# A change to a kernel

A Trainium2 kernel in Tile. Each change is traced through the code before it is run; then its result is given, and at the end why.

## The inputs

From the reference program:

~~~python
D_MODEL = 1024
BATCH = 1
SEQ = 256
DEPTH = 2
CTX_LEN = 256
GRID_W = 64
CONV_DIM = 512
CONV_WIDTH = 31
LRU_DIM = 512
LRU_BLOCKS = 8
LRU_CONV = 4
LRU_C = 8.0
GDN_HEADS = 4
GDN_HEAD_DIM = 128
GDN_DIM = GDN_HEADS * GDN_HEAD_DIM
GDN_CONV = 4
GDN_CHUNK = 64
ATT_HEADS = 8
ATT_KV_HEADS = 2
ATT_HEAD_DIM = 64
ATT_DIM = ATT_HEADS * ATT_HEAD_DIM
ATT_KV_DIM = ATT_KV_HEADS * ATT_HEAD_DIM
ATT_WINDOW = 128
ATT_BLOCK = 128
ROPE_BASE = 10000.0
N_BRANCH = 4
D_FF = 2816
LN_EPS = 1e-5
NORM_EPS = 1e-6
DEEPNORM_ALPHA = (2 * DEPTH) ** 0.25
DEEPNORM_BETA = (8 * DEPTH) ** -0.25
IN_WIDTHS = (CONV_DIM, CONV_DIM, LRU_DIM, LRU_DIM, 3 * GDN_DIM, GDN_DIM, 2 * GDN_HEADS, 2 * GDN_HEADS, ATT_DIM, ATT_KV_DIM, ATT_KV_DIM, N_BRANCH * D_MODEL)
IN_TOTAL = sum(IN_WIDTHS)
kernel_name = 'hybrid_conv_lru_deltanet_swa_flow_block'
_first_inputs = setup_inputs
_narrow_inputs = setup_inputs
~~~

The reference program's inputs, by name, type and shape:

~~~text
x: float32 [1, 256, 1024]
c: float32 [1, 1024]
ctx: float32 [1, 256, 1024]
c_ctx: float32 [1024]
ada_w: float32 [2, 1024, 9216]
ada_b: float32 [2, 9216]
norm_g: float32 [2, 3, 1024]
norm_b: float32 [2, 3, 1024]
ffn_w_in: float32 [2, 2, 1024, 5632]
ffn_w_out: float32 [2, 2, 2816, 1024]
w_in: float32 [2, 1024, 8976]
conv_w: float32 [2, 31, 512]
conv_b: float32 [2, 512]
conv_norm_g: float32 [2, 512]
conv_norm_b: float32 [2, 512]
lru_conv_w: float32 [2, 2, 4, 512]
lru_conv_b: float32 [2, 2, 512]
lru_w_r: float32 [2, 2, 8, 64, 64]
lru_b_r: float32 [2, 2, 512]
lru_w_i: float32 [2, 2, 8, 64, 64]
lru_b_i: float32 [2, 2, 512]
lru_lam: float32 [2, 2, 512]
gdn_conv_w: float32 [2, 2, 4, 1536]
gdn_a_log: float32 [2, 2, 4]
gdn_dt_bias: float32 [2, 2, 4]
gdn_norm_g: float32 [2, 128]
att_sink: float32 [2, 8]
proj_conv: float32 [2, 512, 1024]
proj_lru: float32 [2, 512, 1024]
proj_gdn: float32 [2, 512, 1024]
proj_att: float32 [2, 512, 1024]
w_out: float32 [2, 1024, 1024]
~~~

## The kernel

This version passes the check below. Parts that the changes do not touch are left out, as marked.

~~~python
import math
from contextlib import ExitStack, contextmanager, nullcontext
import numpy as np
import concourse.bacc as bacc
import concourse.bass as bass
import concourse.tile as tile
from concourse import mybir
from concourse._compat import with_exitstack
from concourse.bass_utils import run_bass_kernel_spmd
F32 = mybir.dt.float32
F32R = mybir.dt.float32r
BF16 = mybir.dt.bfloat16
AF = mybir.ActivationFunctionType
ALU = mybir.AluOpType
P = 128
D = 1024
KD = D // P
DEPTH = 2
D_FF = 2816
MF = D_FF // P
LN_EPS = 1e-5
# ... lines 22 to 28 stand in the diff
V_CW, V_CB, V_CG, V_CBB, V_LW, V_LB, V_BR, V_BI, V_LAM, V_GW, V_AL, V_DT, V_GN, V_SK, V_N = (
    0, 124, 128, 132, 136, 168, 176, 184, 192, 200, 296, 298, 300, 301, 309)
NEG = -1e30
N_CH = 16
LO = {"P": "P", "D": "DP", "X": "D"}
ORDER = (
    "PgegegegeggggggggggegeggcvggvggvggvggcggggggggzaaaaggzaaaaclggzaaaagzaaaaclgvvvvvvvvssssssssssssssssDmlmlmmmmmm",
    "PgegegegegggggggggcgegeggcvggvggvggvggcggggggggzggzggzaaaacgzaaaagvvvvvvvvssssssssssssssssDlmlmlmlmmmmm",
)
TAIL = (
    "noooocffcffccgfgfgfg",
    "noocffcffccgggg",
)
LOW = 20000
class Net:
    def __init__(self, ctx, tc, t, out):
        self.tc, self.nc, self.t, self.out = tc, tc.nc, t, out
        self.sb = ctx.enter_context(tc.tile_pool(name="sb", bufs=1))
        self.pp = ctx.enter_context(tc.tile_pool(name="pp", bufs=1, space=bass.MemoryType.PSUM))
        self.dr = ctx.enter_context(tc.tile_pool(name="dr", bufs=1, space=bass.MemoryType.DRAM))
        self.n_ck, self.lo = 0, "DDP"
    @contextmanager
    def later(self, n):
        p0 = self.tc.cur_priority
        self.tc.cur_priority = p0 + n
        yield
        self.tc.cur_priority = p0
    def dbg(self, name, ap):
        if DBG is not None:
            DBG(self.nc, name, ap)
    UNITS = {"T": 6, "G": 8, "M": 2, "C": 2}
    SLOTS = {"F": 5, "Y": 4, "B": 2}
    BANKS = {"pm": 3, "pg": 3, "px": 2}
    def unit(self, tag, dt=F32):
        return self.sb.tile([P, 512], dt, tag=tag, bufs=self.UNITS[tag], name=tag)
    def T(self, dt=F32):
        return self.unit("T", dt)
    def G(self, dt=F32):
        return self.unit("G", dt)
    def slot(self, tag, dt=F32, name=None):
        return self.sb.tile([P, 2048], dt, tag=tag, bufs=self.SLOTS[tag], name=name or tag)
    def F(self, dt=F32, name="F"):
        return self.slot("F", dt, name)
    def Y(self, dt=F32, name="Y"):
        return self.slot("Y", dt, name)
    def ps(self, tag="pm"):
        return self.pp.tile([P, 512], F32, tag=tag, bufs=self.BANKS[tag], name=tag)
    def small(self, n, name, bufs=4):
        return self.sb.tile([P, n], F32, tag="sm_" + name, bufs=bufs, name=name)
    def pair(self, src, tag, at=(None, None)):
# ... lines 79 to 81 left out
    def chunk(self, src, at=None, raw=None):
# ... lines 83 to 85 left out
        if raw is None:
            raw = self.sb.tile([P, 1024], F32, tag="wr", bufs=2, name="wr")
# ... lines 88 to 91 left out
        if at == "G":
            hi, lo = ([self.G(F32R) for _ in range(2)] for _ in range(2))
            parts = [(hi[k], lo[k], raw[:, k * 512:(k + 1) * 512]) for k in range(2)]
        else:
# ... lines 96 to 98 left out
            else:
                hi = self.sb.tile([P, 1024], F32R, tag="wh", bufs=3, name="wh")
                lo = self.sb.tile([P, 1024], F32R, tag="wl", bufs=3, name="wl")
# ... lines 102 to 110 left out
    def consts(self):
        nc, sb = self.nc, self.sb
        self.ident = sb.tile([P, P], F32, name="ident")
# ... lines 114 to 124 left out
        cb = self.sb.tile([P, 2, D], F32, tag="B", bufs=2, name="cb")
# ... lines 126 to 154 left out
    def gate_rows(self, l, j, w, streams):
        nc = self.nc
        g = self.sb.tile([P, 2, D], F32, tag="B", bufs=2, name="gate")
        i0 = (3 * j + 2) * KD
        ps = self.ps("px")
# ... lines 160 to 164 left out
        for s in streams:
            nc.sync.dma_start(g[:, s].rearrange("p (k c) -> p k c", k=KD),
                              scr[:, s].unsqueeze(0).to_broadcast([P, KD, P]))
        self.gate = g
    def norm_rows(self, l, j):
        nc = self.nc
        self.ng = []
        for n in ("norm_g", "norm_b"):
            r = self.sb.tile([P, D], F32, tag="R", bufs=2, name=n)
            nc.scalar.dma_start(r, self.t[n][l, j:j + 1].to_broadcast([P, D]))
            self.ng.append(r)
# ... lines 176 to 182 left out
    def stats(self, halves, name):
        nc = self.nc
        st = self.small(12, name + "s", 2)
        for i, h in enumerate(halves):
# ... lines 187 to 193 left out
    def norm(self, src, r, nm):
        o = []
        for h in src:
            n = self.T()
            self.nc.scalar.activation(n, h, AF.Identity, bias=nm, scale=r)
            o.append(n)
# ... lines 200 to 203 left out
    def centre(self, sums, halves, unit=None):
        nc = self.nc
        nm, ns = self.small(1, "nm"), self.small(1, "ns")
        nc.vector.tensor_scalar(ns, sums[:, 0:1], sums[:, 1:2], -1.0 / (32 * D), op0=ALU.add, op1=ALU.mult)
        nc.vector.tensor_scalar(nm, sums[:, 0:1], sums[:, 1:2], -1.0 / D, op0=ALU.add, op1=ALU.mult)
# ... lines 209 to 211 left out
        for h, x in enumerate(halves):
            nc.scalar.activation(junk[h], x, AF.Square, bias=ns, scale=1.0 / 32, accum_out=var[:, h:h + 1])
# ... lines 214 to 217 left out
    def normed(self, t, sums):
        nc = self.nc
        x = self.xh(t)
        nm, r, n = self.centre(sums, x)
        b = self.small(1, "nb")
        nc.vector.tensor_scalar(b, nm, r, None, op0=ALU.mult)
# ... lines 224 to 240 stand in the diff
                sh = mt[:, 3 * j * KD + i, s:s + 1]
                sc = mt[:, (3 * j + 1) * KD + i, s:s + 1]
                o, p = hf[:, k * P:(k + 1) * P], ps[:, k * P:(k + 1) * P]
                if k % 2:
                    nc.scalar.activation(o, p, AF.Identity, bias=sh, scale=sc)
                else:
                    nc.vector.tensor_scalar(o, p, sc, sh, op0=ALU.mult, op1=ALU.add)
            h3 = hf.rearrange("p (k c) -> p k c", k=4)
            self.split(hh[:, 4 * h:4 * h + 4, tok], hl[:, 4 * h:4 * h + 4, tok], h3)
    def first(self):
        nc = self.nc
        V = nc.vector
        row = self.slot("B", name="row")[:1]
        nc.sync.dma_start(row, self.t["cc"].rearrange("s d -> (s d)").unsqueeze(0))
        ones = self.small(P, "vn")
        V.memset(ones, 1.0)
        self.x = [self.Y(name="x") for _ in range(2)]
        wa = []
        def load_ada():
            k = len(wa)
            wa.append(self.slot("FY"[k % 2], name="wa").rearrange("p (a c) -> p a c", a=2))
            nc.sync.dma_start(wa[k], self.t["adaw"][0, k:k + KD + 1:KD].rearrange("a p c -> p a c"))
# ... lines 263 to 266 left out
        self.cb = self.sb.tile([P, 2, D], F32, tag="B", bufs=2, name="cb")
# ... lines 268 to 271 left out
        xn = []
        for s in range(2):
            mv = self.small(4, "bmv", 2)
            for e in range(2):
                st = self.small(12, "bs", 2)
                for h, x in enumerate(self.xh(2 * s + e)):
# ... lines 278 to 280 left out
            last = V.scalar_tensor_tensor(nm, mv[:, 0::2], -1.0, r, op0=ALU.mult, op1=ALU.mult)
            for e in range(2):
                xn.append([self.G(), self.G()])
                for h, x in enumerate(self.xh(2 * s + e)):
                    nc.scalar.activation(xn[-1][h], x, AF.Identity, bias=nm[:, e:e + 1], scale=r[:, e:e + 1])
        H = self.new_h()
        m, ab = self.modT[0], self.adab[:, 0]
        ws = []
        for k in range(KD):
            pair = slice(k, k + KD + 1, KD)
            if k < KD - 1:
                load_ada()
            w = wa[k]
            with self.tc.issue_after(last.ins) if k == 1 else nullcontext():
                for a in range(2):
                    for s in range(2):
                        acc = m[:, k + KD * a, s:s + 1]
                        if k > 3 and a and s:
                            j = self.sb.tile([P, D], F32, tag="R", bufs=2, name="prod")
# ... lines 300 to 310 left out
            ps = self.ps("pg")
# ... lines 312 to 314 left out
            for s in range(2):
                c = slice(256 * s, 256 * s + 256)
                sh, sc = m[:, k, s:s + 1], m[:, k + KD, s:s + 1]
                nc.scalar.activation(hf[:, c], ps[:, c], AF.Identity, bias=sh, scale=sc)
            self.split(H[0][:, k], H[1][:, k], hf, pool_lo=k > 2)
        return H, ws
    def new_h(self):
        return tuple(self.sb.tile([P, KD, 512], F32R, tag="H", bufs=2, name="h") for _ in range(2))
    def post_norm(self, t, sums):
        nc = self.nc
        x = self.xh(t)
        nm, r, u = self.centre(sums, x, self.ju)
        out = self.small(2, "sum")
        for h in range(2):
            c = slice(h * 512, (h + 1) * 512)
            u2 = self.unit("M")
            nc.vector.scalar_tensor_tensor(u2, x[h], nm, self.ng[0][:, c], op0=ALU.add, op1=ALU.mult)
            nc.vector.scalar_tensor_tensor(x[h], u2, r, self.ng[1][:, c], op0=ALU.mult, op1=ALU.add,
                                           accum_out=out[:, h:h + 1])
        return out
    def mm3(self, ps, w, x, first, last):
        (wh, wl), (xh, xl) = w, x
        nc = self.nc
        nc.tensor.matmul(ps, wh, xh, start=first, stop=False)
        nc.tensor.matmul(ps, wh, xl, start=False, stop=False)
        nc.tensor.matmul(ps, wl, xh, start=False, stop=last)
    def sub(self, w, k, n=P):
        return tuple(x[k] if isinstance(x, list) else x[:, k * n:(k + 1) * n] for x in w)
    def hidden(self, hid, i, pg, pu, c):
# ... lines 344 to 346 left out
        sg = self.G()
        nc.scalar.activation(sg[:, c], pg[:, c], AF.Silu)
        hf = self.G()
# ... lines 350 to 356 left out
    def up_mm(self, ps, w, H, g, k):
        self.mm3(ps[:, g], self.sub(w, k), (H[0][:, k, g], H[1][:, k, g]), k == 0, k == KD - 1)
    def ffn(self, l, f, j, tiles, H, fill, after, start=None):
        lat = len(tiles) == 2
        c = slice(256, 512) if lat else slice(0, 512)
        groups = [c] if lat or start else [slice(0, 256), slice(256, 512)]
        fill = list(fill)
        n_f = 0
        self.lo = "D" if lat else "DDP"
        self.ju = lambda: self.unit("C")
        chunk = self.chunk
        def two(src, at=(None, None)):
            if lat:
                return self.pair(src, "Y", at)
            return [chunk(src[a], at[a]) for a in range(2)]
        for fi, (m0, m1) in enumerate(F_SPLIT):
            hid = []
            m = m0
            if fi == 0:
                nh = 2 if start else 3
                at = ((None, None), (None, "F" if lat else "Y"), ("B" if lat else "Y", "F"))
# ... lines 378 to 383 stand in the diff
                            for i in range(nh):
                                for e in range(2):
                                    self.up_mm(pss[i][e], ws[i][e], H, g, k)
                        for i in range(nh):
                            self.hidden(hid, i, *pss[i], g)
                    else:
# ... lines 390 to 398 stand in the diff
                pg = [self.ps() for _ in range(2)]
                for e in range(2):
                    for k in range(KD):
                        self.up_mm(pg[e], w[e], H, c, k)
                if (m - m0) % 4 == 0:
                    hid.append((self.F(F32R), self.F(F32R)))
                self.hidden(hid, m - m0, *pg, c)
                if fill:
                    fill.pop(0)()
            if fi == 0:
                self.gate_rows(l, j, 0.5, (1,) if lat else (0, 1))
                self.norm_rows(l, j)
            n = (m1 - m0) // 2
            src = [[self.t["f2"][l, f, dh, i] for i in range(m0 // 2, m1 // 2)] for dh in range(2)]
            if fi < len(F_SPLIT) - 1:
                for dh in range(2):
                    ps = {t: self.ps("px" if t == 3 else "pm") for t in tiles}
                    ws = []
                    for i in range(n):
                        i0 = m0 // 2 + i
                        if i == n - 1 and not i % 2:
                            ws.append(chunk(src[dh][i]))
                        elif not i % 2:
                            ws += two(self.t["f2"][l, f, dh, i0:i0 + 2])
                        w = ws[i]
                        for t in tiles:
                            self.down_mm(ps[t], hid, t, n, i, w)
                        if fill and i % 2:
                            fill.pop(0)()
                    for t in tiles:
                        self.resid(t, dh, ps[t], ALPHA if fi == 0 else 1.0)
            else:
# ... lines 431 to 444 stand in the diff
        t1 = self.unit("M")
        nc.vector.tensor_mul(t1, ps, self.gate[:, 0 if t < 2 else 1, dh * 512:(dh + 1) * 512])
        if sums is not None:
            nc.vector.scalar_tensor_tensor(x, x, scale, t1, op0=ALU.mult, op1=ALU.add, accum_out=sums[:, dh:dh + 1])
        elif scale != 1.0:
            nc.vector.scalar_tensor_tensor(x, x, scale, t1, op0=ALU.mult, op1=ALU.add)
        elif dh == 0:
            nc.gpsimd.tensor_add(x, x, t1)
        else:
            nc.vector.tensor_add(x, x, t1)
    def z_mm(self, ps, w, H, c):
        for k in range(KD):
            self.mm3(ps[:, c], self.sub(w, k), (H[0][:, k, c], H[1][:, k, c]), k == 0, k == KD - 1)
    def z(self, l, i, H, c):
        if i in self.zw:
            return self.zw.pop(i)
        w = self.chunk(self.t["win"][l, i])
        ps = self.ps()
        self.z_mm(ps, w, H, c)
        return ps
    def z_head(self, l, H, idx):
        self.zw = {}
        ws = [self.chunk(self.t["win"][l, i], at="F" if n >= 3 else None) for n, i in enumerate(idx)]
# ... lines 468 to 475 stand in the diff
        if bias is None:
            nc.scalar.activation(acc, src, AF.Copy, scale=w(3))
        else:
            nc.scalar.activation(acc, src, AF.Identity, scale=w(3), bias=bias)
# ... lines 480 to 483 left out
    def softplus(self, z, n, u):
        nc = self.nc
        V = nc.vector
# ... lines 487 to 489 left out
        nc.scalar.activation(e, a, AF.Exp, scale=-1.0)
        V.tensor_scalar(r, e, 2.0, None, op0=ALU.add)
# ... lines 492 to 497 left out
        V.scalar_tensor_tensor(q, q, 1.0, e, op0=ALU.add, op1=ALU.mult)
        V.tensor_scalar(a, z, 0.0, None, op0=ALU.max)
        V.scalar_tensor_tensor(q, q, 2.0, a, op0=ALU.mult, op1=ALU.add)
        return q
    def gdn_conv(self, l, H, last, ty, cv):
# ... lines 503 to 505 left out
        for h in range(4):
            ps = self.z(l, (Z_GQ, Z_GK, Z_GV)[ty] + h, H, c)
            v = ps.rearrange("p (s t) -> p s t", s=2)[:, s0:]
            for d in range(2):
                src = v if d == 0 else v[:, :, ::-1]
                acc = self.G()
                a3 = acc.rearrange("p (s t) -> p s t", s=2)[:, s0:]
                o = V_GW + (d * 12 + ty * 4 + h) * 4
                self.conv4(a3, src, lambda j: self.vec[:, o + j:o + j + 1])
                th = self.G()
                nc.scalar.activation(th[:, c], acc[:, c], AF.Tanh, scale=0.5)
                dst = cv[d].rearrange("p (n h t) -> p n h t", n=N_CH, h=4)[:, 8 * s0:, h]
                nc.vector.scalar_tensor_tensor(
                    dst, th[:, c].rearrange("p (n t) -> p n t", t=32), 1.0,
                    acc[:, c].rearrange("p (n t) -> p n t", t=32), op0=ALU.add, op1=ALU.mult)
            yield
    def gdn_scalars(self, l, H):
        nc = self.nc
        V = nc.vector
        raw, hi, lo = self.G()[:, :P], self.G(F32R)[:, :P], self.G(F32R)[:, :P]
        nc.scalar.dma_start(raw, self.t["wab"][l])
        self.split(hi, lo, raw)
        ps = self.ps("pg")
        for k in range(KD):
            self.mm3(ps[:16], self.sub((hi, lo), k, 16), (H[0][:, k], H[1][:, k]), k == 0, k == KD - 1)
        zt = self.G()
        nc.scalar.copy(zt[:16], ps[:16])
        pt = self.ps("pg")
        for i in range(4):
            nc.tensor.transpose(pt[:, i * 16:(i + 1) * 16], zt[:16, i * P:(i + 1) * P], self.ident[:16, :16])
# ... lines 536 to 541 left out
            pd = self.ps("pg")
# ... lines 543 to 552 left out
        A = ab[:, :, 0, :]
# ... lines 554 to 562 left out
        be = self.small(32, "beta", 1)
        b3 = be.rearrange("p (d n) -> p d n", d=2)
        nc.scalar.activation(b3, ab[:, :, 1, :], AF.Tanh, scale=0.5)
        V.tensor_scalar(be, be, 0.5, 0.5, op0=ALU.mult, op1=ALU.add)
        pg = self.ps("pg")
# ... lines 568 to 594 left out
        pr = self.ps("pg")
# ... lines 596 to 606 left out
        ps = self.ps("pg")
# ... lines 608 to 613 left out
    def gdn_keys(self, q, k, dec, q0):
        nc = self.nc
        V = nc.vector
# ... lines 617 to 622 left out
        for g, d in order:
            pk = self.transposed(k[d], g)
            kr = self.G()
# ... lines 626 to 628 left out
            if 4 * g >= q0:
                todo.append((1, self.transposed(q[d], g)))
# ... lines 631 to 651 left out
        A = []
        for g, d in order:
            pk = self.ps("pg")
            for i, c in enumerate(self.chunks(k[d], g)):
                nc.tensor.matmul(pk[:, i * P:(i + 1) * P], c, c, start=True, stop=True)
            a = self.G()
# ... lines 658 to 668 left out
        for n in ("egc", "ik", "kst"):
            V.tensor_mul(self.gcst("h_" + n).rearrange("p (n h) -> p n h", h=4),
                         gs[n].unsqueeze(2).to_broadcast([P, 32, 4]),
                         self.gcst("hm").unsqueeze(1).to_broadcast([P, 32, 4]))
        blk = self.Y(name="blk")[:, :1024]
        for d in range(2):
            for h in range(4):
                nc.sync.dma_start(blk[d * 64 + h:(d + 1) * 64:4],
                                  self.ascr[d].rearrange("(h s) (n k c) -> h k n s c", h=4, n=N_CH, k=4)[h, h])
        b3 = blk.rearrange("p (s c) -> p s c", s=32)
        for s in range(1, 31):
            tmp = self.unit("M")
            t3 = tmp[:, :s * (31 - s)].rearrange("p (e c) -> p e c", e=s)
            V.tensor_mul(t3, b3[:, s:s + 1, s + 1:].to_broadcast([P, s, 31 - s]),
                         b3[:, :s, s:s + 1].to_broadcast([P, s, 31 - s]))
            V.tensor_add(b3[:, :s, s + 1:], b3[:, :s, s + 1:], t3)
            if s % 6 == 0:
                yield
        V.memset(blk[:, ::33], 1.0)
        nc.sync.dma_start(self.rscr, blk)
        for g, d in order:
            if 4 * g < q0:
                continue
            pq = self.ps("pg")
            for i, (a, b) in enumerate(zip(self.chunks(k[d], g), self.chunks(q[d], g))):
# ... lines 694 to 698 left out
    def gdn_scan(self, last):
        nc = self.nc
        V = nc.vector
        gs = self.gs
        q0 = 8 if last else 0
        tbl = lambda m, d, n: self.gcst(m).rearrange("p (n h) -> p n h", h=4)[:, d * N_CH + n]
        wk = self.F(name="wk")
        rx = self.F(name="rx")
# ... lines 707 to 711 left out
        S = lambda d, e: wk[:, (2 * d + e % 2) * 512:(2 * d + e % 2 + 1) * 512]
        def load(j):
            w = self.F(name="gt").rearrange("p (d e c) -> p d e c", d=2, e=4)
            ae = o = None
            if 2 * j >= q0:
                nc.sync.dma_start(w[:, :, :3], self.gsp[j])
                ae, o = self.G(), self.G()
# ... lines 719 to 721 left out
            pw, pu = self.ps("pg"), self.ps("pg")
            for d in dirs:
                m = rx[:, 1024 + (j % 2) * 512 + d * 256:1024 + (j % 2) * 512 + (d + 1) * 256]
                for i in range(2):
                    n = 2 * j + i
                    c, z = slice(i * P, (i + 1) * P), slice((2 * d + i) * P, (2 * d + i + 1) * P)
                    r = rx[:, d * 512 + n * 32:d * 512 + (n + 1) * 32].unsqueeze(1).to_broadcast([P, 4, 32])
                    for o_, t_ in ((w[:, d, 3, c], "h_egc"), (m[:, c], "h_ik")):
                        nc.gpsimd.tensor_mul(o_.rearrange("p (h t) -> p h t", h=4), r,
                                             tbl(t_, d, n).unsqueeze(2).to_broadcast([P, 4, 32]))
# ... lines 732 to 734 left out
            for d in dirs:
                V.tensor_mul(w[:, d, 1].rearrange("p (i c) -> p i c", i=2),
                             pu[:, d * 256:(d + 1) * 256].rearrange("p (i c) -> p i c", i=2),
                             col(gs["bp"], d, 2 * j, 2).unsqueeze(2).to_broadcast([P, 2, P]))
            return w, ae, o
        nxt = load(0)
        for n in range(N_CH):
# ... lines 742 to 746 left out
            if n:
                pa = self.ps("pg")
                for d in dirs:
                    for h in range(4):
                        hs = slice(32 * h, 32 * h + 32)
                        nc.tensor.matmul(pa[hs, d * P:(d + 1) * P], w[:, d, 3, i * P + 32 * h:i * P + 32 * h + 32],
                                         S(d, n)[:, h * P:(h + 1) * P], start=True, stop=True)
                for d in dirs:
                    vn[d] = self.small(P, "vn", 4)
                    V.scalar_tensor_tensor(vn[d], pa[:, d * P:(d + 1) * P], col(gs["nbp"], d, n), w[:, d, 1, c],
                                           op0=ALU.mult, op1=ALU.add)
            if n < N_CH - 1:
                pu = [None, None]
                for d in dirs:
                    kx = self.G()
                    V.tensor_mul(kx.rearrange("p (h e) -> p h e", h=4),
                                 w[:, d, 0, c].unsqueeze(1).to_broadcast([P, 4, P]),
                                 tbl("h_kst", d, n).unsqueeze(2).to_broadcast([P, 4, P]))
                    if n:
                        nc.gpsimd.tensor_mul(S(d, n + 1).rearrange("p (h e) -> p h e", h=4),
                                             S(d, n).rearrange("p (h e) -> p h e", h=4),
                                             gs["cd"][:, d * N_CH + n].unsqueeze(2).to_broadcast([P, 4, P]))
                    pu[d] = self.ps("pg")
                    for h in range(4):
                        nc.tensor.matmul(pu[d][:, h * P:(h + 1) * P], kx[:, h * P:(h + 1) * P], vn[d],
                                         start=True, stop=True)
                for d in dirs:
                    if n:
                        V.tensor_add(S(d, n + 1), pu[d], S(d, n + 1))
                    else:
                        V.tensor_copy(S(d, n + 1), pu[d])
            if n >= q0:
                po = self.ps("pg")
                for d in dirs:
# ... lines 781 to 783 left out
                    if n == 0:
                        nc.scalar.activation(o[:, oc], pe, AF.Copy, scale=col(gs["rq"], d, n))
                    else:
                        for h in range(4):
                            nc.tensor.matmul(pq[32 * h:32 * h + 32], w[:, d, 2, i * P + 32 * h:i * P + 32 * h + 32],
                                             S(d, n)[:, h * P:(h + 1) * P], start=True, stop=True)
                        nc.scalar.activation(o[:, oc], pq, AF.Copy, scale=col(gs["eq"], d, n))
# ... lines 791 to 796 left out
    def gdn_init(self):
        nc = self.nc
        dr = lambda n, s: self.dr.tile(s, F32, tag=n, bufs=1, name=n)
        self.gc_t = self.sb.tile([P, 776], F32, tag="R", bufs=2, name="gcst")
        nc.sync.dma_start(self.gc_t, self.t["gcst"])
        self.capr = self.sb.tile([P, P], F32R, tag="capr", bufs=1, name="capr")
# ... lines 803 to 808 left out
    def gdn(self, l, H, last):
        nc = self.nc
        k, q = ([self.F(name="cv") for _ in range(2)] for _ in range(2))
# ... lines 812 to 814 left out
        dec = [self.Y(name="dec") for _ in range(2)]
# ... lines 816 to 846 left out
        V = nc.vector
# ... lines 848 to 853 left out
        pj = self.ps("pg")
# ... lines 855 to 867 left out
        pt = self.ps("pg")
# ... lines 869 to 880 left out
        ps = self.z(l, Z_GZ + h, H, c)
# ... lines 882 to 887 left out
    def lru_init(self):
        nc = self.nc
        V = nc.vector
        vec = self.vec
# ... lines 892 to 906 left out
    def lru_tile(self, l, H, last, i):
        nc = self.nc
        V = nc.vector
        vec = self.vec
        oc = slice(256, 512) if last else slice(0, 512)
        c2, c4, hb = self.lc["c2"], self.lc["c4"], self.lc["hb"]
        ps = self.z(l, Z_LX + i, H, slice(0, 512))
# ... lines 914 to 916 left out
        pg = self.z(l, Z_LG + i, H, oc)
# ... lines 918 to 920 left out
        V.tensor_add(w[:, oc], w[:, oc], pg[:, oc])
        nc.scalar.activation(w[:, oc], w[:, oc], AF.Tanh, scale=math.sqrt(2 / math.pi))
        V.scalar_tensor_tensor(w[:, oc], w[:, oc], 1.0, pg[:, oc], op0=ALU.add, op1=ALU.mult)
        wl = self.T()
        nc.scalar.dma_start(wl, self.t["lruw"][l, i])
        A, B = self.lc["wk"]
        xc, tr, ti, u = A[:, :1024], A[:, 1024:], B[:, :1024], B[:, 1024:]
        for d in range(2):
# ... lines 929 to 931 left out
            cw = vec[:, V_LW + j * 4:V_LW + j * 4 + 4]
            x3 = xc[:, dc].rearrange("p (s t) -> p s t", s=2)
            nc.gpsimd.tensor_scalar(x3, src, cw[:, 3:4], vec[:, V_LB + j:V_LB + j + 1], op0=ALU.mult, op1=ALU.add)
# ... lines 935 to 940 left out
            nc.scalar.activation(tr[:, dc], pr, AF.Tanh, scale=0.5, bias=hb[:, j:j + 1])
            nc.scalar.activation(ti[:, dc], pi, AF.Tanh, scale=0.5, bias=hb[:, 8 + j:9 + j])
            nc.scalar.activation(u[:, dc], tr[:, dc], AF.Tanh, scale=c2[:, j:j + 1], bias=c2[:, j:j + 1])
            nc.scalar.activation(tr[:, dc], tr[:, dc], AF.Exp, scale=c4[:, j:j + 1], bias=c4[:, j:j + 1])
        nc.scalar.activation(u, u, AF.Sqrt, scale=-1.0)
        V.scalar_tensor_tensor(xc, ti, 1.0, xc, op0=ALU.add, op1=ALU.mult)
        V.scalar_tensor_tensor(u, tr, 1.0, u, op0=ALU.add, op1=ALU.mult)
# ... lines 948 to 956 left out
    def conv_init(self):
        V = self.nc.vector
        vec = self.vec
        cw = vec[:, V_CW:V_CW + 124]
        V.tensor_scalar(cw, cw, 0.5, None, op0=ALU.mult)
        cg = vec[:, V_CG:V_CG + 8]
        V.tensor_scalar(cg, cg, 0.5, None, op0=ALU.mult)
        self.cc = dict(cw=cw, cg=cg)
        self.cspill = self.dr.tile([P, 4, 512], F32, tag="cspill", bufs=1, name="cspill")
    def conv(self, l, H, last, i):
        nc = self.nc
        V = nc.vector
        vec = self.vec
# ... lines 970 to 975 left out
        pg = self.z(l, Z_CG + i, H, c)
        nc.scalar.activation(u, pg[:, c], AF.Tanh, scale=0.5)
        pa = self.z(l, Z_CA + i, H, c)
        V.scalar_tensor_tensor(u, u, 1.0, pa[:, c], op0=ALU.add, op1=ALU.mult)
        w = lambda j: cw[:, i * 31 + j:i * 31 + j + 1]
        nc.scalar.activation(acc, u, AF.Identity, scale=w(15), bias=vec[:, V_CB + i:V_CB + i + 1])
        u3, a3 = (x.rearrange("p (s t) -> p s t", t=256) for x in (u, acc))
        with self.later(LOW):
            for j in range(31):
                d = j - 15
                if d == 0:
                    continue
                o, x = (a3[:, :, :256 - d], u3[:, :, d:]) if d > 0 else (a3[:, :, -d:], u3[:, :, :256 + d])
                V.scalar_tensor_tensor(o, x, w(j), o, op0=ALU.mult, op1=ALU.add)
            nc.sync.dma_start(self.cspill[:, i, c], acc)
    def conv_norm(self, last, y):
        nc = self.nc
        V = nc.vector
        s0 = 1 if last else 0
        cg = self.cc["cg"]
        g4 = cg[:, :4].unsqueeze(2).to_broadcast([P, 4, P])
        b4 = cg[:, 4:].unsqueeze(2).to_broadcast([P, 4, P])
        for t in range(2 * s0, 4):
# ... lines 999 to 1002 left out
            for i in range(4):
                nc.tensor.transpose(pt[:, i * P:(i + 1) * P], n[:, i * P:(i + 1) * P], self.ident)
            r, nm = self.stats([pt], "b")
            nc.scalar.activation(n, pt, AF.Identity, scale=r, bias=nm)
            pt = self.ps("px")
            for i in range(4):
                nc.tensor.transpose(pt[:, i * P:(i + 1) * P], n[:, i * P:(i + 1) * P], self.ident)
# ... lines 1010 to 1016 left out
    def att_z(self, l, H, last):
        nc = self.nc
        V = nc.vector
        full = slice(0, 512)
        c = slice(256, 512) if last else full
        S = {"pr": []}
        def load():
            ac = self.sb.tile([P, 898], F32, tag="R", bufs=2, name="acst")
            nc.sync.dma_start(ac, self.t["acst"])
            S["ac"] = ac
        def rope(ps, c, f):
            rot, cos, sin = S["ac"][:, 0:128], S["ac"][:, 128:384], S["ac"][:, 384:640]
            nc.scalar.copy(f[:, c], ps[:, c])
            pr = self.ps("px")
            nc.tensor.matmul(pr[:, :256], rot, f[:, 256:], start=True, stop=True)
            a = self.T()
            V.tensor_mul(a[:, :256], pr[:, :256], sin)
            V.tensor_mul(f[:, 256:], f[:, 256:], cos)
            V.tensor_add(f[:, 256:], f[:, 256:], a[:, :256])
        def k():
            load()
            S["kv"] = self.slot("B", name="kv")
            u = [S["kv"][:, e * 512:(e + 1) * 512] for e in range(4)]
            kf = u[3]
            S["vt"] = u[2]
            rope(self.z(l, Z_AK, H, full), full, kf)
            S["kz"] = []
            for i in range(2):
                kk = u[i]
                V.tensor_scalar(kk, kf, S["ac"][:, 896 + i:897 + i], None, op0=ALU.mult)
                S["kz"].append(kk)
        def v():
# ... lines 1049 to 1052 left out
            for t in range(4):
                nc.tensor.transpose(pt[:, t * P:(t + 1) * P], vf[:, t * P:(t + 1) * P], self.ident)
            nc.scalar.copy(S["vt"], pt)
        def q(g):
            if g == 0:
                S["q"] = self.slot("B", name="q")
            rope(self.z(l, Z_AQ + g, H, c), c, S["q"][:, g * 512:(g + 1) * 512])
        return S, [k, v] + [lambda g=g: q(g) for g in range(4)]
    def att(self, S, tiles):
        for t in tiles:
            self.att_scores(S, t, 0)
            for g in range(4):
                if g < 3:
                    self.att_scores(S, t, g + 1)
                self.att_values(S, t, g)
                yield
    def att_scores(self, S, t, g):
        nc = self.nc
        V = nc.vector
        sk = self.vec[:, V_SK:V_SK + 8].rearrange("p (k g) -> p g k", k=2)[:, g]
        band = [S["ac"][:, 640:768], S["ac"][:, 768:896]]
        q = S["q"][:, g * 512 + t * P:g * 512 + (t + 1) * P]
        w = (4 if t >= 2 else 2) * P
        mx, den, es = (self.small(2, n, 3) for n in ("mx", "den", "es"))
        ps = [self.ps("px") for _ in range(w // 256)]
        if t < 2:
            ps = [ps[0][:, :w], ps[0][:, w:]]
        for kv in range(2):
            nc.tensor.matmul(ps[kv], q, S["kz"][kv][:, :w], start=True, stop=t < 2)
            if t >= 2:
                o = 5 - t
                nc.tensor.matmul(ps[kv][:, o * P:(o + 1) * P], self.ident, band[t - 2], start=False, stop=True)
            V.reduce_max(mx[:, kv:kv + 1], ps[kv], axis=mybir.AxisListType.X)
        V.scalar_tensor_tensor(mx, mx, 0.125, sk, op0=ALU.mult, op1=ALU.max)
        V.tensor_sub(es, sk, mx)
        V.tensor_scalar(mx, mx, -1.0, None, op0=ALU.mult)
        pr = [self.T() for _ in range(w // 256)]
        if t < 2:
            pr = [pr[0][:, :w], pr[0][:, w:]]
        for kv in range(2):
            nc.scalar.activation(pr[kv], ps[kv], AF.Exp, scale=0.125, bias=mx[:, kv:kv + 1],
                                 accum_out=den[:, kv:kv + 1])
        nc.scalar.activation(es, es, AF.Exp)
        V.tensor_add(den, den, es)
        V.reciprocal(den, den)
        S["pr"].append((pr, den))
    def att_values(self, S, t, g):
        nc = self.nc
        V = nc.vector
        pr, den = S["pr"].pop(0)
        nk = 4 if t >= 2 else 2
        w = nk * P
        if g == 0:
            S["ya"] = self.T()
        pt = [self.ps("px") for _ in range(w // 256)]
        if t < 2:
            pt = [pt[0][:, :w], pt[0][:, w:]]
        for kv in range(2):
            for kt in range(nk):
                nc.tensor.transpose(pt[kv][:, kt * P:(kt + 1) * P], pr[kv][:, kt * P:(kt + 1) * P], self.ident)
            nc.scalar.copy(pr[kv], pt[kv])
        po = self.ps("px")
        for kv in range(2):
            o = po[:, 64 * kv:64 * kv + 64]
            for kt in range(nk):
                nc.tensor.matmul(o, pr[kv][:, kt * P:(kt + 1) * P],
                                 S["vt"][:, kt * P + 64 * kv:kt * P + 64 * kv + 64],
                                 start=kt == 0, stop=kt == nk - 1)
        V.tensor_mul(S["ya"][:, g * P:(g + 1) * P].rearrange("p (k e) -> p k e", k=2),
                     po[:, :P].rearrange("p (k e) -> p k e", k=2), den.unsqueeze(2).to_broadcast([P, 2, 64]))
        if g == 3:
            pt = self.ps("px")
            for e in range(4):
                nc.tensor.transpose(pt[:, e * P:(e + 1) * P], S["ya"][:, e * P:(e + 1) * P], self.ident)
# ... lines 1127 to 1129 left out
    def y_split(self, b, c):
# ... lines 1131 to 1136 left out
        for e in range(2):
            self.dbg(f"y{self.l}_{('conv', 'lru', 'gdn', 'att')[b]}_{e}",
                     y[e].bitcast(F32).rearrange("p (g t) -> p g t", g=4)[:, :, c])
        return y
    def merge(self, l, b, y, H, last, first, i2):
        nc = self.nc
        c = slice(256, 512) if last else slice(0, 512)
        if True:
            w = self.chunk(self.t["prj"][l, b, i2])
            if last and b in (0, 2):
                for m in range(2):
                    i = Z_GATE + 8 * b + 2 * i2 + m
                    gw = self.chunk(self.t["win"][l, i], raw="F" if m else None)
                    self.zw[i] = self.ps()
                    self.z_mm(self.zw[i], gw, H, c)
            for m in range(2):
                i = 2 * i2 + m
                pg = self.z(l, Z_GATE + 8 * b + i, H, c)
                th = self.unit("M")
                nc.scalar.activation(th[:, c], pg[:, c], AF.Tanh, scale=0.5)
                ps = self.ps("pg" if b in (0, 2) else "pm")
# ... lines 1158 to 1161 left out
                dst = self.mrg[i // 4][:, (i % 4) * 512 + c.start:(i % 4) * 512 + c.stop]
                if first:
                    nc.vector.scalar_tensor_tensor(dst, th[:, c], 1.0, ps[:, c], op0=ALU.add, op1=ALU.mult)
                else:
                    nc.vector.scalar_tensor_tensor(th[:, c], th[:, c], 1.0, ps[:, c], op0=ALU.add, op1=ALU.mult)
                    nc.gpsimd.tensor_add(dst, dst, th[:, c])
    def mixer(self, l, H, last, after):
        nc = self.nc
        tiles = (2, 3) if last else (0, 1, 2, 3)
        c = slice(256, 512) if last else slice(0, 512)
        self.vec = self.sb.tile([P, V_N], F32, tag="vec", bufs=1, name="vec")
        nc.scalar.dma_start(self.vec, self.t["vec"][l])
        self.l = l
        self.ysp = [self.dr.tile([P, 4, 512], F32, tag=f"ysp{b}", bufs=1, name="ysp") for b in range(4)]
        for s in range(2):
            if not (last and s == 0):
                nc.sync.dma_start(self.xspill[s], self.x[s])
        self.z_head(l, H, [Z_GK + h for h in range(4)] + [Z_AK if last else Z_GQ])
        S, extra = self.att_z(l, H, last)
        self.conv_init()
        self.gdn_init()
        st = dict(
            g=self.gdn(l, H, last), v=self.gdn_values(l, H, last), s=self.gdn_scan(last),
            e=(f() for f in extra), a=self.att(S, tiles), z=(self.gdn_z(l, H, last, h) for h in range(4)),
            c=(self.conv(l, H, last, i) for i in range(4)), l=self.lru(l, H, last), m=self.merges(l, H, last, c))
        ws = {}
# ... lines 1188 to 1190 left out
        if last:
            mh = [a.rearrange("p (k t) -> p k t", k=KD) for a in (self.F(F32R), self.F(F32R))]
            spots = ("F", "F", "G", "G", "Y", None, None, None)
        else:
            spots = ("F", "F", "F", "F", "F", "G", "G", None)
        self.ju = self.T
        def fetch(n0, n1):
            for n in range(n0, n1):
                ws[n] = self.chunk(self.t["wo"][l, n // 4, n % 4], at=spots[n])
        def conv_out():
            y[0] = self.new_y()
            self.conv_norm(last, y[0])
            yield
        def gdn_out():
            y[1] = self.new_y()
            for t in tiles:
                self.gdn_out(t, y[1])
                yield
        def merge_conv():
            for i in range(4):
                self.merge(l, 0, y[0], H, last, False, i)
                yield
        def merge_gdn():
            for i in range(4):
                self.merge(l, 2, y[1], H, last, False, i)
                if last:
                    self.mh_split(mh, i, c)
                yield
        def fetches():
            for i in range(4 if last else 7):
                fetch(i, i + 1)
                yield
        self.emit(dict(n=conv_out(), o=gdn_out(), c=merge_conv(), g=merge_gdn(), f=fetches()), TAIL[l], "nocgf")
        if not last:
            mh = self.new_h()
            for i in range(4):
                self.mh_split(mh, i, c)
        self.x = [None, None]
        for s in range(2):
            if not (last and s == 0):
                self.x[s] = self.Y(name="x")
                nc.sync.dma_start(self.x[s], self.xspill[s])
# ... lines 1233 to 1246 stand in the diff
                self.lo = LO[ch]
            else:
                next(streams[ch], None)
        for ch in rest:
            for _ in streams[ch]:
                pass
    def merges(self, l, H, last, c):
        self.mrg = [self.sb.tile([P, 2048], F32, tag="B", bufs=2, name="mrg") for _ in range(2)]
# ... lines 1255 to 1259 left out
    def mh_split(self, mh, i2, c):
        n = c.stop - c.start
        for i in (2 * i2, 2 * i2 + 1):
            s = self.mrg[i // 4][:, (i % 4) * 512 + c.start:(i % 4) * 512 + c.stop]
            self.split(mh[0][:, i, :n], mh[1][:, i, :n], s, pool_lo=n == 512 and i % 2 == 0)
    def wo_mm(self, ps, mh, t, i, w):
        for k2 in range(2):
            k = 2 * i + k2
# ... lines 1268 to 1282 stand in the diff
            last = l == DEPTH - 1
            A = self.ada
            box, after = boundary(l, 1)
            self.ffn(l, 0, 0, every, H,
                     (A(l, 0, 2) + A(l, 1, 1) + A(l, 1, 0) + A(l, 1, 2) if not last else []) + A(l, 2, 1) + A(l, 2, 0)
                     + A(l, 2, 2), after, start=ws0 if l == 0 else None)
            H = box["H"]
            box, after = boundary(l, 2)
            self.mixer(l, H, last, after)
            H = box["H"]
            if not last:
                self.load_c()
                box, after = boundary(l + 1, 0)
                self.ffn(l, 1, 2, every, H, A(l + 1, 0, 1) + A(l + 1, 0, 0) + A(l + 1, 0, 2) + A(l + 1, 1, 1) + A(l + 1, 1, 0) + A(l + 1, 1, 2),
                         after)
                for s in range(2):
                    self.dbg(f"xc{l}_{s}", self.x[s])
                H = box["H"]
            else:
                def fin(t, sums):
                    self.post_norm(t, sums)
                    for h, x in enumerate(self.xh(t)):
# ... lines 1305 to 1311 left out
def tables():
    o = {}
    i, j = np.arange(P)[:, None], np.arange(P)[None, :]
    same = i // 32 == j // 32
# ... lines 1316 to 1326 left out
    inv = (10000.0 ** (-np.arange(16, dtype=np.float32) / 16)).astype(np.float32)
    ang = np.concatenate([(t // 64).astype(np.float32)[None] * inv[:, None],
                          (t % 64).astype(np.float32)[None] * inv[:, None]], 0)
# ... lines 1330 to 1333 left out
    o["acst"] = np.concatenate([x.astype(np.float32) for x in (rot, cos, sin, b0, b1, m)], 1)
    o["ident"] = np.eye(P, dtype=np.float32)
    return o
def lay(a):
# ... lines 1338 to 1370 left out
    vec = [
# ... lines 1372 to 1393 left out
~~~

## The check

Each version is built for the chip and then run in the instruction-level simulator with its race detector on. The run must end, and the outputs must be finite and agree with the reference within bounds. A version can fail by a data race, a semaphore race, a deadlock, NaN or inf, wrong values, a read of memory that it has not written, or a refusal by the build. The simulator fills memory that was never written with NaN and refuses most reads of bytes that still belong to an earlier tile. Tile gives a tile its slot at its first write; tiles of one tag take their slots in the order in which the code first writes them, while other ready work may be reordered; a deadlock over slots is found when the kernel is built. The race detector takes semaphore waits and drains, with what follows from them, as order. Queue order serves between TensorE's matmuls and transposes, except in the row-tile case below; on another engine it does not order a compute instruction's write after an earlier compute instruction's read, whatever the distance. It also counts as data races, when nothing orders them, two engines on one PSUM bank and 32-partition quadrant, reads included; two matmuls from different row tiles of one tiling mode into one bank and quadrant; and two Pool instructions in which different Q7 cores both read or both write the same 16 partitions, the cores being counted from each operand's start partition. A wait on an engine's compute instruction covers its earlier compute instructions. Most reads of SBUF or PSUM bytes last written under another tensor's name are refused, padding included.

## Change 1, to the kernel above

~~~diff
--- before.py
+++ after.py
@@ -22,7 +22,7 @@
 NORM_EPS = 1e-6
 ALPHA = (2 * DEPTH) ** 0.25
 F_SPLIT = ((0, 6), (6, 14), (14, 22))
-DOWN_AT = (("Y", "Y", None, None), ("G", "G", "F", None))
+DOWN_AT = (("Y","Y",None,None),("G","G","F","B"))
 DBG = None
 Z_CA, Z_CG, Z_LX, Z_LG, Z_GQ, Z_GK, Z_GV, Z_GZ, Z_AQ, Z_AK, Z_AV, Z_GATE = (
     0, 4, 8, 12, 16, 20, 24, 28, 32, 36, 37, 38)
@@ -224,17 +224,17 @@
         for h in range(2):
             nc.scalar.activation(n[h], x[h], AF.Identity, bias=b, scale=r)
         return n
-    def modulate(self, l, j, t, sums, dst):
+    def modulate(self, l, j, t, xn, dst):
         nc = self.nc
         s = 0 if t < 2 else 1
         hh, hl = dst
-        xn = self.normed(t, sums)
         tok = slice(t * P, (t + 1) * P)
         mt = self.modT[l]
         for h in range(2):
             ps = self.ps("pg")
             for k in range(4):
-                nc.tensor.transpose(ps[:, k * P:(k + 1) * P], xn[h][:, k * P:(k + 1) * P], self.ident)
+                self.held = nc.tensor.transpose(ps[:, k * P:(k + 1) * P], xn[h][:, k * P:(k + 1) * P],
+                                                self.ident).ins
             hf = self.T()
             for k in range(4):
                 i = 4 * h + k
@@ -378,6 +378,8 @@
                 ws = start or [two(self.t["f1"][l, f, 2 * (m0 + i):2 * (m0 + i) + 2], at[i]) for i in range(nh)]
                 hid.append((self.F(F32R), self.F(F32R)))
                 for g in groups:
+                    if lat:
+                        self.finish()
                     if start:
                         pss = [[self.ps() for _ in range(2)], [self.ps(), self.ps("px")]]
                         for k in range(KD):
@@ -390,9 +392,13 @@
                         for i in range(nh):
                             pg = [self.ps() for _ in range(2)]
                             for e in range(2):
-                                for k in range(KD):
-                                    self.up_mm(pg[e], ws[i][e], H, g, k)
+                                with self.hold():
+                                    for k in range(KD):
+                                        self.up_mm(pg[e], ws[i][e], H, g, k)
+                            if i == 0:
+                                self.finish(1)
                             self.hidden(hid, i, *pg, g)
+                        self.finish()
                 m += nh
             for m in range(m, m1):
                 w = two(self.t["f1"][l, f, 2 * m:2 * m + 2])
@@ -431,14 +437,31 @@
                 while fill:
                     fill.pop(0)()
                 ws = [[chunk(src[dh][i], at=DOWN_AT[dh][i]) for i in range(n)] for dh in range(2)]
-                for t in tiles:
-                    sums = self.small(2, "sum")
-                    for dh in range(2):
-                        ps = self.ps()
+                def mm(t, dh, sums):
+                    ps = self.ps()
+                    with self.hold():
                         for i in range(n):
                             self.down_mm(ps, hid, t, n, i, ws[dh][i])
-                        self.resid(t, dh, ps, 1.0, sums)
-                    after(t, sums)
+                    self.resid(t, dh, ps, 1.0, sums)
+                self.out_loop(tiles, mm, after)
+    def hold(self):
+        ins, self.held = self.held, None
+        return self.tc.issue_after(ins) if ins is not None else nullcontext()
+    def out_loop(self, tiles, mm, after):
+        self.rest = []
+        for n, t in enumerate(tiles):
+            sums = self.small(2, "sum")
+            mm(t, 0, sums)
+            if n >= 2:
+                self.rest.pop(0)()
+            mm(t, 1, sums)
+            f = after(t, sums)
+            if f:
+                self.rest.append(f)
+    def finish(self, n=2):
+        for _ in range(n):
+            if self.rest:
+                self.rest.pop(0)()
     def resid(self, t, dh, ps, scale, sums=None):
         nc = self.nc
         x = self.xh(t)[dh]
@@ -468,8 +491,12 @@
         for n, i in enumerate(idx):
             self.zw[i] = self.ps("px" if n >= 3 else "pm")
         for g in (slice(0, 256), slice(256, 512)):
-            for i, w in zip(idx, ws):
-                self.z_mm(self.zw[i], w, H, g)
+            for n, (i, w) in enumerate(zip(idx, ws)):
+                with self.hold():
+                    self.z_mm(self.zw[i], w, H, g)
+                if n == 1:
+                    self.finish(1)
+            self.finish()
     def conv4(self, acc, src, w, bias=None):
         nc = self.nc
         n = acc.shape[-1]
@@ -1233,14 +1260,13 @@
         self.gate_rows(l, 1, 0.5, (1,) if last else (0, 1))
         self.norm_rows(l, 1)
         fetch(4 if last else 7, 8)
-        for t in tiles:
-            sums = self.small(2, "sum")
-            for dh in range(2):
-                ps = self.ps()
+        def mm(t, dh, sums):
+            ps = self.ps()
+            with self.hold():
                 for i in range(4):
                     self.wo_mm(ps, mh, t - 2 if last else t, i, ws[4 * dh + i])
-                self.resid(t, dh, ps, ALPHA, sums)
-            after(t, sums)
+            self.resid(t, dh, ps, ALPHA, sums)
+        self.out_loop(tiles, mm, after)
     def emit(self, streams, order, rest):
         for ch in order:
             if ch in LO:
@@ -1268,15 +1294,16 @@
             self.mm3(ps, tuple(a[:, k, t * P:(t + 1) * P] for a in mh), self.sub(w, k2, 512), k == 0, k == KD - 1)
     def run(self):
         nc = self.nc
+        self.held, self.rest = None, []
         self.consts()
         H, ws0 = self.first()
         def boundary(l, j):
             box = {}
             def after(t, sums):
-                sums = self.post_norm(t, sums)
+                xn = self.normed(t, self.post_norm(t, sums))
                 if "H" not in box:
                     box["H"] = self.new_h()
-                self.modulate(l, j, t, sums, box["H"])
+                return lambda: self.modulate(l, j, t, xn, box["H"])
             return box, after
         every = (0, 1, 2, 3)
         for l in range(DEPTH):
~~~

### Trace

1. The hunks, in diff order.
- `DOWN_AT`: the last down chunk of `dh` 1 moves from the `wh`/`wl` tags to tag B.
- `modulate`: takes `xn` ready-made and records its last transpose in `self.held`.
- `ffn` head: adds `finish` and `hold` around the first up products.
- `ffn` tail: `out_loop` replaces the plain loop. `hold`, `out_loop` and `finish` are new.
- `z_head`: adds `hold`, and `finish` at `n == 1` and at each group's end.
- Mixer tail: uses `out_loop`. `run` initialises the state, and `after` returns a closure. Tags touched include T, pg, pm, H and B.

2. Are all H columns written before they are read? With four tiles, `out_loop` pops f0 at n=2 and f1 at n=3, leaving f2 and f3 in `rest`. In `ffn`, group 0 reads columns 0:256, which tiles 0 and 1 wrote. `finish(1)` at `i == 0` writes 256:384, and `self.finish()` after the i loop writes 384:512 before group 1. `z_head` does the same: `if n == 1: self.finish(1)`, then `self.finish()` before the second slice. With `lat`, `if lat: self.finish()` precedes the products. All reads follow their writes.

3. Can `self.rest.pop(0)()` meet an empty list? It runs only for n >= 2, when two closures have been appended by `return lambda`. `fin` shows no closure, but the latent run has tiles (2, 3), so n stops at 1. The late binding in the lambda is safe, since `xn`, `t`, `l` and `j` belong to each call.

4. Is T (6 slots) enough at the mixer tail, where `self.ju = self.T`? The junk allocation in `centre` is left out; the printed uses point to two T units per call. First-write order is j0 j0 x0 x0 j1 j1 x1 x1 hf0 hf0 j2 j2 x2 x2 hf1 hf1 j3 j3 x3 x3. When x1 lands, x0 and x1 hold 4. Transposes free x0, and hf0 takes 2. When x2 lands, the holders are x1, hf0 and x2, six in all. hf1's first half follows the transposes that free x1's first half, and so on.

5. H has 2 slots, and at layer 0 `mh` holds both until the last `wo_mm`, so the splits of hf0 and hf1 wait. Does `hold` close a circle? `mm(3, 1)` must issue after the last transpose of `modulate(1)`. That transpose needs x1 and a pg bank, and a bank frees once hf0's first half is written. None of these needs H. The last `wo_mm` therefore runs, `mh` is released, and the splits proceed. This closes without a cycle.

6. Banks: `z_head` holds pm 3 and px 2 while the deferred transposes use pg 3, which nothing else holds there. In `ffn` without `start`, up products use pm. `hold` clears `self.held` at once, and each edge points only to an earlier traced transpose on the same engine. The statistics are consumed by `normed` before deferral, so the `ng`, `sum` and `nm` tiles are not kept longer.

7. Tag B: `SLOTS` gives it 2 slots of 8 KiB. A `[P, 2, D]` F32 tile is exactly one slot. Its tenants are `cb`, `gate`, `mrg`, `kv`, `q`, `row` and, with `lat`, one head chunk. The chunk body for a named `at` is left out, but `("B" if lat else "Y", "F")` already sends B through `pair`, so the tag name is accepted there.

8. Who holds B when `ws[1][3]` is first written in `ffn(0, 0)`? `gate` holds one slot. `cb` was read by the ada fills; its layer-0 list ends in `A(l, 2, 2)`, and `while fill: fill.pop(0)()` runs before `ws`. `cb` is finished, so its slot frees and the chunk fits.

9. Next is `ffn(0, 1)`, called as `self.ffn(l, 1, 2, ...)` after `self.load_c()`. The fresh `cb` takes one B slot, and `gate_rows` takes the other. The fills here are only `A(l + 1, 0, .)` and `A(l + 1, 1, .)`. The remaining three, `A(l, 2, 1) + A(l, 2, 0) + A(l, 2, 2)` with l = 1, are passed to `ffn(1, 0)`. The printed code calls `load_c` only in the `if not last` branch before `ffn(0, 1)`. The `ada` body is left out; if it reads `self.cb`, as the reload after the mixer (which takes B for `kv`, `q` and `mrg`) indicates, this `cb` lives on into `ffn(1, 0)`.

10. At the tail of `ffn(0, 1)` both B slots are then taken, and `ws[1][3]` is a third tenant. To free `gate`, every `resid` must finish through `nc.vector.tensor_mul(t1, ps, self.gate[...])`. For dh = 1 that `ps` comes from `down_mm(ps, hid, t, n, i, ws[dh][i])` with i = 3. Those products need `ws[1][3]`, which needs the slot. That branch is a circle.

11. Can `cb` be freed instead by running the layer-1 fills early, as other ready work? They are traced after `ffn(1, 0)`'s head chunks and its first later pair. The chunks with no `at` take `wh`/`wl` (3 each) and release them only after `up_mm` on the new H. That H needs tiles 0 to 3 through `post_norm`, hence every dh = 1 `resid`. R is also full: `norm_g` and `norm_b` stay until the last `post_norm`, so a `prod` tile in R, as `first` uses, could not be first written. The escape depends on the hidden tags of `ada`, but the visible orders point back into the circle.

12. The old entry `None` took the third `wh`/`wl` pair: (dh 0: i = 2, 3) and (dh 1: i = 3) make 3. It asked nothing of B, so this circle is new. In the final latent `ffn`, no fill follows, and B holds only `gate` and the chunk.

13. Forecast: the deferral, bank use and column order close. The B chunk in `ffn(0, 1)` needs a third slot of two while `gate` waits on that chunk and `cb` waits on the next `ffn`. The build should find a slot deadlock before any value is computed. The remaining doubt is the hidden body of `ada`.

Verdict before the run: it deadlocks (chance of passing: 22 in 100).

### Result

The version deadlocked.

~~~text
DeadlockException: Deadlock detected!
Tile norm_g_13351 (needed by I-13352, InstDMACopy from kernel.py::174) is waiting for a slot of tag 'R' of pool 'sb' (bufs=2); all of that tag's slots are held by norm_b_10409, norm_g_10407.
Tile wB_12258 (needed by I-12259, InstTensorCopy from kernel.py::104) is waiting for a slot of tag 'B' of pool 'sb' (bufs=2); all of that tag's slots are held by cb_9738, gate_10398.
Tile wr_12699 (needed by I-12700, InstDMACopy from kernel.py::88) is waiting for a slot of tag 'wr' (without tag= or offset=, a tile's tag is its name) of pool 'sb' (bufs=2); all of that tag's slots are held by wr_12256, wr_12693.
Tile pm_12452 (needed by I-12453, InstMatmult from kernel.py::338) is waiting for a slot of tag 'pm' (without tag= or offset=, a tile's tag is its name) of pool 'pp' (bufs=3); all of that tag's slots are held by pm_12290, pm_12358, pm_12386.
Tile wh_12695 (needed by I-12697, InstTensorCopy from kernel.py::104) is waiting for a slot of tag 'wh' (without tag= or offset=, a tile's tag is its name) of pool 'sb' (bufs=3); all of that tag's slots are held by wh_12221, wh_12227, wh_12689.
If the tiles on a line above must be live at the same time, raise bufs= for their tag or give some of them another tag.
  line 1418, in kernel: nc = build(arrays)
  line 1413, in build: with tile.TileContext(nc, schedule_with_timeline_sim=True) as tc:
~~~

## Trying a fix

Steps 9 to 11 found this fault: wB_12258 is `ws[1][3]` in `ffn(0, 1)`; tag B's two slots are held by cb_9738 and gate_10398. The `"B"` entry of `DOWN_AT` set it off, so that chunk needs its former `wh`/`wl` pair; the deferral stays.

~~~diff
--- before.py
+++ after.py
@@ -23,5 +23,5 @@
 ALPHA = (2 * DEPTH) ** 0.25
 F_SPLIT = ((0, 6), (6, 14), (14, 22))
-DOWN_AT = (("Y","Y",None,None),("G","G","F","B"))
+DOWN_AT = (("Y", "Y", None, None), ("G", "G", "F", None))
 DBG = None
 Z_CA, Z_CG, Z_LX, Z_LG, Z_GQ, Z_GK, Z_GV, Z_GZ, Z_AQ, Z_AK, Z_AV, Z_GATE = (
~~~

The last down chunk leaves B to `cb` and `gate`. The three `None` entries need three `wh` and three `wl` slots, exactly the count available, and are written before the next head's chunks. The products can then finish and release them. The remaining risk is in the deferred closures of the second layer, which the deadlock hid: T, pg and H lifetimes, or a hold edge. Their visible orders close, so passing is likely. Chance of passing: 88 in 100.

The patched version passed the check.

The pass confirms that with `None` back the slot cycle is gone and the deferred closures fit beside it; it was not run on a chip. It does not test T, pg, H or the hold edges singly. The patch cures the fault and keeps the deferral. It gives up the B placement in every `ffn`, also where steps 8 and 12 find room in B; no run tested a choice per call.

## Why change 1 failed

The rule comes from the message and the check's terms: a tile gets its slot at its first write, and only once one of its tag is free, so at least one holder must be released without work that depends on the waiting tile. In `ffn(0, 0)` `gate` waits for the chunk too, but by step 8 the slot of `cb` comes free; in `ffn(0, 1)` neither slot does. Before the change the `None` entry protected these lines: the chunk drew on `wh` and `wl`, with `bufs=3` each, whatever `cb` and `gate` held in B.

On a chip. The build stops while the instructions are being ordered, so no program exists and nothing reaches a chip.

The trace in hindsight. The forecast was right. Step 10 decided it, and steps 9 and 11 supplied the other half, that `cb` outlives `ffn(0, 1)`.

Step 9 rested on the left-out `ada` and `load_c` bodies. The message bears it out that a `cb` still holds a slot; that its last readers are the fills of `ffn(1, 0)` remains a reading of left-out lines. Step 11's claim that R is full is borne out by the message. Step 12's count of three `wh` pairs agrees with `bufs=3`, and the patched version, which relies on it, passed. Step 4 inferred its T units partly from left-out lines of `centre`; the pass shows that the six slots suffice, not that its order of first writes is exact.

To carry over. When a weight chunk is moved to another pool tag, list that tag's live tiles at every call of the shared routine, including a tile whose last readers belong to the next call. Then check that at least one slot comes free without work that depends, directly or through later tiles, on the new chunk; one holder that waits for the chunk does no harm while another slot can come free.
